# A change to a kernel

A Trainium2 kernel in raw Bass. Each change is traced through the code before it is run; then its result is given, and at the end why.

## The inputs

From the reference program:

~~~python
D_MODEL = 1024
BATCH = 1
SEQ = 512
DEPTH = 1
CTX_LEN = 256
GRID_W = 64
EPS = 1e-6
N_ATTN_HEADS = 8
ATTN_DH = 64
ATTN_DV = 2 * ATTN_DH
ATTN_QK_DIM = N_ATTN_HEADS * 2 * ATTN_DH
ATTN_V_DIM = N_ATTN_HEADS * ATTN_DV
ATTN_SCALE = ATTN_DH ** -0.5
ATTN_QBLOCK = 128
ROPE_THETA = 10000.0
ROPE_AXIS_DIM = ATTN_DH // 2
D_SSD = D_MODEL
SSD_HEADDIM = 64
SSD_HEADS = D_SSD // SSD_HEADDIM
SSD_GROUPS = 4
SSD_HPG = SSD_HEADS // SSD_GROUPS
SSD_STATE = 128
SSD_CONV_W = 3
SSD_CHUNK = 64
XBC_DIM = D_SSD + 2 * SSD_GROUPS * SSD_STATE
IN_SPLITS = (ATTN_QK_DIM, 2 * ATTN_QK_DIM, 2 * ATTN_QK_DIM + ATTN_V_DIM, 2 * ATTN_QK_DIM + ATTN_V_DIM + D_SSD, 2 * ATTN_QK_DIM + ATTN_V_DIM + D_SSD + XBC_DIM, 2 * ATTN_QK_DIM + ATTN_V_DIM + D_SSD + XBC_DIM + 2 * SSD_HEADS)
IN_COLS = IN_SPLITS[-1] + 2 * D_MODEL
N_EXPERTS = 64
EXPERT_FF = 256
SHARED_FF = 256
TOP_K = 8
N_EXPERT_GROUPS = 8
TOPK_GROUPS = 4
ROUTED_SCALE = 2.5
MOE_BLOCK = 128
DEPTH_2 = 2
HEAD_DIM = 64
def setup_inputs(seed=0):
    out = dict(first_inputs(seed))
    for name, value in second_inputs(seed + 1).items():
        if name != "x":
            out[name + "_2"] = value
    return out
def setup_inputs(seed=0):
    import zlib
    import numpy as np
    out = dict(_drawn_inputs(seed))
    spreads = {}
    factors = {'lam_k2': 2.92, 'd_skip': 2.817, 'conv_b_2': 4.95}
    for name, (base, spread) in spreads.items():
        noise = np.random.default_rng([zlib.crc32(name.encode()), seed]).standard_normal(out[name].shape)
        drawn = base * np.exp(spread * noise) if base else spread * noise
        out[name] = jnp.asarray(drawn.astype(out[name].dtype))
    for name, factor in factors.items():
        out[name] = (out[name] * factor).astype(out[name].dtype)
    return out
~~~

## The kernel

This version passes the check below. Parts that the changes do not touch are left out, as marked.

~~~python
import itertools
import numpy as np
import concourse.bass as bass
from concourse import mybir
from contextlib import ExitStack
F32 = mybir.dt.float32
ACT = mybir.ActivationFunctionType
ALU = mybir.AluOpType
AX = mybir.AxisListType.X
P = 128
D = 1024
KD = D // P
SEQ = 512
NT = SEQ // P
CTX = 256
NC = CTX // P
EPS = 1e-6
GW = 512
SLOTS = 2
F32R = mybir.dt.float32r
RAW_SLOTS, PART = 4, 2048
# ... lines 22 to 27 stand in the diff
        self.sem, self.n = sem, 0
    def __call__(self, eng, ins):
        self.n += 1
        ins.then_inc(self.sem, 1)
        eng.wait_ge(self.sem, self.n)
class Ring:
    def __init__(self, buf, landed, used):
# ... lines 35 to 39 left out
class Chip:
    def __init__(self, nc, ctx, t):
# ... lines 42 to 45 left out
        self.ps = ctx.enter_context(nc.psum_tensor("banks", [P, 8, GW], F32))
# ... lines 47 to 56 left out
        self.ring = Ring(self.sb(ctx, "weights", [P, SLOTS, KD * GW]),
                         [self.sem(f"weights_landed{i}") for i in range(SLOTS)], self.sem("weights_used"))
        self.gate = self.sb(ctx, "gate_rows", [P, 2, D])
        self.split = SplitRing(self)
# ... lines 61 to 66 left out
    def sb(self, ctx, name, shape, dt=F32, lined=True):
        if lined and shape[0] == P and int(np.prod(shape[1:])) >= 2 * P:
            self.line_up(ctx)
        self.uid += 1
        start = (self.nc.sbuf_base + 31) // 32 * 32
        tensor = ctx.enter_context(self.nc.sbuf_tensor(f"{name}_{self.uid}", shape, dt))
        self.placed[id(tensor)] = (tensor, name, start, shape)
        return tensor
    def rounded(self, tensor):
        _, name, start, shape = self.placed[id(tensor)]
        self.uid += 1
        return self.nc.alloc_sbuf_tensor_at(f"{name}_r_{self.uid}", shape, F32R, offset=start)
    def over(self, tensor, name, shape, dt, skip=0):
# ... lines 80 to 84 left out
    def sem(self, name):
        self.uid += 1
        s = self.nc.alloc_semaphore(f"{name}_{self.uid}")
        self.sems.append(s)
        return s
# ... lines 90 to 136 left out
        self.kept, self.settled, self.lent = None, False, None
# ... lines 138 to 150 left out
        self.lent = self.highs % 2
# ... lines 152 to 187 left out
    def high(self, c, act):
        if self.high_made:
            self.high_made = False
            return
        n = self.highs
        self.highs += 1
        act.wait_ge(self.landed[n % RAW_SLOTS], self.fill[n])
        if n in self.borrowed:
            act.wait_ge(self.used, self.borrowed[n][1])
        elif n - 2 in self.borrowed:
            act.wait_ge(self.used, n - 3)
        elif n >= 2:
            act.wait_ge(self.used, n - 1)
        z = self.sizes[n]
        c.nc.scalar.activation(self.pair(n)[0][:, 0:z], self.raw[n % RAW_SLOTS][:, 0:z], ACT.Copy).then_inc(self.high_ready, 1)
# ... lines 203 to 210 left out
        high, low = self.pair(n)
# ... lines 212 to 221 left out
def split_stage(c, pairs):
    nc = c.nc
    with ExitStack() as s:
        rounded = c.sem("values_rounded")
        block = s.enter_context(nc.Block())
        @block.scalar
        def _(act):
            for high, _, values in pairs:
                nc.scalar.activation(high, values, ACT.Copy).then_inc(rounded, 1)
        @block.vector
        def _(dve):
            for n, (high, low, values) in enumerate(pairs):
                dve.wait_ge(rounded, n + 1)
# ... lines 235 to 241 left out
        c.split.owed = 0
    c.nc.tensor.matmul(out, lhs[0], rhs[1], start=False, stop=False)
    return c.nc.tensor.matmul(out, lhs[1], rhs[0], start=False, stop=stop)
def warm(c, bank, n):
    for _ in range(n):
        c.nc.tensor.matmul(c.ps[:, bank, 0:P], c.ident[:], c.ident[:], start=True, stop=True)
# ... lines 248 to 314 left out
DH = 64
# ... lines 316 to 318 left out
def dilated_attention(c, triples, pair, tiles):
    nc = c.nc
    J = len(triples)
    with ExitStack() as s:
# ... lines 323 to 382 left out
        def _(act):
            for i in range(J + 4):
                if i < J:
                    act.wait_ge(biased, i + 1)
                    nc.scalar.activation(pr[:, i % 3], pr[:, i % 3], ACT.Exp, bias=nm[:, i % 3:i % 3 + 1],
                                         scale=DH ** -0.5, accum_out=total[:, i % 3:i % 3 + 1]).then_inc(expd, 1)
# ... lines 389 to 427 left out
def project_heads(c, jobs, src, ahead=None, given=None, spare=(), scratch=None, pool_work=None, beside=None, tables=None, late=None, first=None, begun=None, opened=None):
    nc = c.nc
    ready = len(begun.pairs) if begun else 0
# ... lines 431 to 434 left out
    with ExitStack() as s:
# ... lines 436 to 510 left out
        def _(act):
# ... lines 512 to 515 left out
            for i, (job, w) in enumerate(works):
# ... lines 517 to 521 left out
                if w["rope"]:
                    if r >= 2:
                        act.wait_ge(roped, r - 1)
                    nc.scalar.activation(raw[:, r % 2, 0:n], bank, ACT.Copy, scale=w.get("scale", 1.0)).then_inc(rawed, 1)
                    r += 1
                else:
                    if w.get("shape"):
                        bank = w["shape"](bank)
                    nc.scalar.activation(w["out"], bank, ACT.Copy, scale=w.get("scale", 1.0)).then_inc(left, 1)
# ... lines 531 to 533 left out
        def _(dve):
# ... lines 535 to 552 left out
            for i, (job, w) in enumerate(works):
# ... lines 554 to 557 left out
                if w["rope"]:
# ... lines 559 to 562 left out
                    nc.vector.scalar_tensor_tensor(raw_low[:, 0:n], c.ps[0:w["m"], i % 4, 0:n], w.get("scale", 1.0), raw[:, r % 2, 0:n].bitcast(F32), ALU.mult, ALU.subtract).then_inc(lowed, 1)
# ... lines 564 to 571 left out
class Rows:
# ... lines 573 to 577 left out
    def square(self, c, act, t, junk):
        c.nc.scalar.activation(junk, c.x[:, t], ACT.Square, scale=1.0 / 32, accum_out=self.mean[:, t:t + 1]).then_inc(self.squared, 1)
# ... lines 580 to 585 left out
class Turn:
    def __init__(self, c, row, xg, rs, rooted, banks, high, low):
        self.row, self.xg, self.rs, self.rooted, self.banks, self.high, self.low = row, xg, rs, rooted, banks, high, low
        self.weighted, self.turned = c.sem("turn_weighted"), c.sem("turn_turned")
        self.highs, self.lows = c.sem("turn_high"), c.sem("turn_low")
    def weigh(self, c, dve, t):
# ... lines 592 to 595 left out
        c.nc.vector.scalar_tensor_tensor(self.xg[:, t % 2], c.x[:, t], self.rs[:, t:t + 1], self.row, ALU.mult, ALU.mult).then_inc(self.weighted, 1)
    def turn(self, c, pe, t, settle=False):
        pe.wait_ge(self.weighted, t + 1)
# ... lines 599 to 647 left out
        self.c, self.res, self.rows, self.turn = c, res, rows, turn
    def act(self, act):
        c, res, rows, turn = self.c, self.res, self.rows, self.turn
# ... lines 651 to 667 left out
        c, res, rows = self.c, self.res, self.rows
# ... lines 669 to 709 left out
        c, res, rows, turn = self.c, self.res, self.rows, self.turn
# ... lines 711 to 726 left out
        c, res, rows = self.c, self.res, self.rows
# ... lines 728 to 762 left out
class TurnPlain(Turn):
    def weigh(self, c, dve, t):
# ... lines 765 to 767 left out
        c.nc.vector.tensor_scalar(self.xg[:, t % 2], c.x[:, t], self.rs[:, t:t + 1], None, ALU.mult).then_inc(self.weighted, 1)
    def block(self, c, k, t):
        return c.hT[:, k, t * P:(t + 1) * P], c.ps[:, self.banks(t, k // 4), (k % 4) * P:(k % 4 + 1) * P]
    def out_v(self, c, dve, t):
        dve.wait_ge(self.turned, 2 * t + 1)
        for k in range(4):
            to, frm = self.block(c, k, t)
            c.nc.vector.tensor_scalar(to, frm, c.scale2[:, k:k + 1], c.shift2[:, k:k + 1], ALU.mult, ALU.add)
    def out_a(self, c, act, t):
        act.wait_ge(self.turned, 2 * t + 2)
        for k in range(4, KD):
            to, frm = self.block(c, k, t)
# ... lines 780 to 782 left out
        c, res, rows, turn = self.c, self.res, self.rows, self.turn
# ... lines 784 to 812 left out
def final_product(c, pe, res, place, n):
    weights = []
# ... lines 815 to 818 left out
        high, low = weights[hf]
# ... lines 820 to 829 left out
def project_norm(c, w, groups, lhs, gain, scratch, rows_of, ahead, begun, rows_late=None):
# ... lines 831 to 833 left out
        rows, turn = rows_of(s, scratch[1])
# ... lines 835 to 872 left out
def ffn(c, l, big, src, gain, next_rows, ahead, early, store, opened, following):
    nc, t = c.nc, c.t
    w_up, w_down = t["w_up_2"][l], t["w_down_2"][l]
    with ExitStack() as s:
        gT = big.rearrange("p (k n) -> p k n", n=SEQ)
        ready = len(opened.pairs)
# ... lines 879 to 883 left out
        conv, bias = columns[:, 0:3], columns[:, 3]
# ... lines 885 to 904 left out
        own, first, second = (own_high, own_low), (src[0][:, 0:4], src[0][:, 4:8]), (src[1][:, 0:4], src[1][:, 4:8])
# ... lines 906 to 957 left out
        def _(act):
# ... lines 959 to 967 left out
            for f in range(KF + 1):
# ... lines 969 to 972 left out
                if f < KF:
                    for v in range(2):
# ... lines 975 to 978 left out
                        nc.scalar.activation(a[:, f % 2, v], c.ps[:, 2 * (f % 4) + v], ACT.Identity, scale=conv[:, 2, ch:ch + 1],
                                             bias=bias[:, ch:ch + 1]).then_inc(begun, 1)
# ... lines 981 to 1069 left out
class ForgetBeside:
    def __init__(self, c, s, fx, t, lf):
# ... lines 1072 to 1076 left out
        self.ready, self.summed, self.parted = c.sem("forget_ready"), c.sem("forget_summed"), c.sem("forget_parted")
    def sp(self, sp):
# ... lines 1079 to 1082 left out
        sp.dma_start(self.bf[:], t["b_f_2"].unsqueeze(0).to_broadcast([P, B_HEADS])).then_inc(self.landed, 16)
        sp.dma_start(fx.pick[:], t["pick"]).then_inc(self.landed, 16)
    def pe(self, pe, i, left):
# ... lines 1086 to 1091 left out
        if i == 5:
            pe.wait_ge(self.ready, 5)
# ... lines 1094 to 1098 left out
    def act(self, act, i):
        c, fx = self.c, self.fx
        if i == 3:
            act.wait_ge(self.ready, 1)
            c.nc.scalar.activation(fx.e, fx.e, ACT.Exp, scale=-1.0).then_inc(self.ready, 1)
            act.wait_ge(self.ready, 2)
            c.nc.scalar.activation(fx.e, fx.e, ACT.Ln, bias=1.0).then_inc(self.ready, 1)
# ... lines 1106 to 1108 left out
    def dve(self, dve, i, left):
        c, fx, lf = self.c, self.fx, self.lf
        if i == 2:
# ... lines 1112 to 1116 left out
            c.nc.vector.scalar_tensor_tensor(fx.e, fx.z, -1.0, fx.z, ALU.mult, ALU.max).then_inc(self.ready, 1)
        if i == 4:
            dve.wait_ge(self.ready, 3)
            for n in (0, 2):
                c.nc.vector.scalar_tensor_tensor(lf[:, :, n * B_HEADS:(n + 1) * B_HEADS], fx.z, 0.0, fx.e, ALU.min, ALU.subtract).then_inc(self.ready, 1)
# ... lines 1122 to 1163 left out
def fox(c, t, room):
# ... lines 1165 to 1169 left out
    own = slice(0, DH), slice(DH, P)
# ... lines 1171 to 1281 left out
def block2(c, out, y_dram, acc):
    nc, t = c.nc, c.t
    gains = t["norm_gains_2"]
    def row(sp, dst, src, landed):
        sp.dma_start(dst, src.to_broadcast([P, D])).then_inc(landed, 16)
# ... lines 1287 to 1290 left out
    with ExitStack() as s2:
        kept = [c.over(acc, f"weight_part{i}", [P, PART], F32R, i * PART) for i in range(2)]
        kept += [c.sb(s2, f"weight_part{i}", [P, PART], F32R) for i in range(2, 4)]
        c.split.kept = kept if c.split.highs % 2 else kept[2:4] + kept[0:2]
        rows = c.sb(s2, "norm_rows", [P, 2, D])
# ... lines 1296 to 1316 left out
        with ExitStack() as s:
            plain = c.sb(s, "oT_parts", [P, 2, KA, SEQ])
            rounded = c.rounded(plain)
# ... lines 1320 to 1322 left out
            with ExitStack() as sa:
# ... lines 1324 to 1354 left out
                for cc in range(4):
                    own = slice(cc * P, (cc + 1) * P)
# ... lines 1357 to 1437 left out
        c.split.kept = None
# ... lines 1439 to 1486 left out
SSD_H, SSD_G, SSD_P = 16, 4, 64
# ... lines 1488 to 1530 left out
def front(c, h, hc, low, lowc, lam, cond, subln, ssd_gain, yT, xt, btok, bT, cT, taps, bias, loads, conv_first):
    nc, t = c.nc, c.t
    flat = lambda a: a[:].rearrange("p a b -> p (a b)")
    with ExitStack() as s:
# ... lines 1535 to 1556 left out
        silud = c.sem("cond_silu")
# ... lines 1558 to 1561 left out
        done, rowed, columned, ready = c.sem("ada_done"), c.sem("ada_rows"), c.sem("ada_columns"), c.sem("ada_ready")
# ... lines 1563 to 1569 left out
        def place(i, z):
            to, tile = dst[i]
            return to[:, 4 * z:4 * z + 4, tile * P:(tile + 1) * P]
        @block.sync
        def _(sp):
# ... lines 1575 to 1587 left out
            sp.dma_start(lv, t["lambdas"].unsqueeze(0).to_broadcast([P, 4, 64])).then_inc(lambda_in, 16)
# ... lines 1589 to 1593 left out
        def _(pe):
# ... lines 1595 to 1611 left out
            def columns_of(i):
                pe.wait_ge(rowed, i + 1)
                if i >= 2:
                    pe.wait_ge(ready, i - 1)
# ... lines 1616 to 1618 left out
            pe.wait_ge(silud, 1)
# ... lines 1620 to 1636 left out
        def _(act):
            def square(i):
                if i:
                    act.wait_ge(summed, i)
                nc.scalar.activation(sq, src[i], ACT.Square, scale=1.0 / 32, accum_out=ss[:, i:i + 1]).then_inc(summed, 1)
# ... lines 1642 to 1644 left out
            def high(k):
                m = mcol[k // 4][:, :, k % 4]
                nc.scalar.activation(h[0][:, k], low[:, k], ACT.Identity, scale=m[:, 0, 0:1], bias=m[:, 1, 0:1]).then_inc(highs, 1)
                nc.scalar.activation(hc[0][:, k], lowc[:, k], ACT.Identity, scale=m[:, 0, 1:2], bias=m[:, 1, 1:2]).then_inc(highs, 1)
            act.wait_ge(columns_in, 16)
            nc.scalar.activation(cond[:], columns[:, COND:COND + 16].rearrange("p (k w) -> p k w", w=2), ACT.Silu).then_inc(silud, 1)
# ... lines 1651 to 1662 left out
            act.wait_ge(ready, 2)
# ... lines 1664 to 1668 left out
            act.wait_ge(ready, 4)
# ... lines 1670 to 1680 left out
        def _(dve):
            L = lambda ins: c.vlink(dve, ins)
            def scale(i):
# ... lines 1684 to 1695 left out
            def column(i):
                kind, half = 1 - i % 2, i // 2
                m = mcol[half][:, i % 2]
                at = ADA_B + 8 * kind + 4 * half
                dve.wait_ge(columned, i + 1)
                b = columns[:, at:at + 4].unsqueeze(2).to_broadcast([P, 4, 2])
                ps = c.ps[:, 2 + i % 2, 0:8].rearrange("p (k w) -> p k w", w=2)
                if kind:
                    g = columns[:, PRE_MIX + 4 * half:PRE_MIX + 4 * half + 4].unsqueeze(2).to_broadcast([P, 4, 2])
                    L(nc.vector.tensor_tensor(m, ps, b, ALU.add))
                    nc.vector.scalar_tensor_tensor(m, m, 1.0, g, ALU.add, ALU.mult).then_inc(ready, 1)
                else:
                    nc.vector.tensor_tensor(m, ps, b, ALU.add).then_inc(ready, 1)
# ... lines 1709 to 1749 left out
            dve.wait_ge(ready, 2)
# ... lines 1751 to 1762 left out
            dve.wait_ge(ready, 4)
# ... lines 1764 to 1768 left out
def ssd(c, s0, w_in, h, hc, xt, yT, drow, first):
    nc, t = c.nc, c.t
    HG = SSD_H // SSD_G
    GP = HG * SSD_P
    bT = c.sb(s0, "B_T", [P, SSD_G, CTX + SEQ])
    cT = c.sb(s0, "C_T", [P, SSD_G, SEQ])
    dt = c.sb(s0, "dt", [P, TC, 2 * SSD_H])
    da = c.sb(s0, "dt_a", [P, TC, 2 * SSD_H])
    tri = c.sb(s0, "triangles", [P, 5, P])
    LE, GT, GE, LT, ONES = range(5)
    ex = c.sb(s0, "decays", [P, TC, 6 * SSD_H])
# ... lines 1780 to 1783 left out
    column = lambda n: plan_of_rows[:, P + n:P + n + 1]
    IS_LOW, MOVES, STAYS, OWN, ONE = 0, 1, 5, 9, 11
# ... lines 1786 to 1789 left out
    def z_step(pe, g, tile, k):
        if g not in z_weights:
            z_weights[g] = [a.rearrange("p (k n) -> p k n", n=GP) for a in c.split.take(pe)]
        at = (g * NT + tile) * GP
        return mm3(c, early_z[:, at:at + GP], [a[:, k, tile * P:(tile + 1) * P] for a in h], [a[:, k] for a in z_weights[g]], k == 0, k == KD - 1)
    with ExitStack() as s:
        btok = c.sb(s, "B_tokens", [P, TC, SSD_G * P], lined=False)
        with ExitStack() as b:
            taps = c.sb(b, "taps", [P, 3, 16])
            bias = c.sb(b, "conv_bias", [P, 16])
            arow = c.sb(b, "a_row", [P, 2 * SSD_H])
            dbias = c.sb(b, "dt_bias", [P, 2 * SSD_H])
            spare = c.rounded(hs[1])
            c.split.kept = [spare[:, n] for n in range(NT)]
            def loads(sp, landed):
                sp.dma_start(arow[:], t["a_log"].rearrange("a d h -> a (d h)").to_broadcast([P, 2 * SSD_H])).then_inc(landed, 16)
                sp.dma_start(dbias[:], t["dt_bias"].rearrange("a d h -> a (d h)").to_broadcast([P, 2 * SSD_H])).then_inc(landed, 16)
                sp.dma_start(tri[:], t["tri"].rearrange("a p n -> p a n")).then_inc(landed, 16)
                sp.dma_start(drow[:], t["d_skip"].to_broadcast([P, SSD_H])).then_inc(landed, 16)
                sp.dma_start(plan_of_rows[:], t["exponent"]).then_inc(landed, 16)
                return 5
            first(btok, bT, cT, taps, bias, loads, conv_tiles(w_in))
            conv_project(c, w_in, h, hc, xt, bT, cT, btok, taps, bias, yT[:].rearrange("p k n -> p (k n)"))
            xparts = c.rounded(c.x)[:].rearrange("p t d -> p (t d)")
            exponents = xparts[:, PART:2 * PART].rearrange("p (t h n) -> p t h n", t=NT, h=HG)
            building_r = xparts[:, PART:PART + SEQ]
            building = building_r.bitcast(F32)
            sums = bT[0:96, :, 0:P]
# ... lines 1818 to 1823 stand in the diff
                c.split.buffers(c, bb)
                first_z = c.split.highs + 1
                in_place = [c.rounded(c.ring.buf)[:].rearrange("p s n -> p (s n)")[:, n * PART:(n + 1) * PART] for n in range(RAW_SLOTS)]
                high_rooms = [xparts[:, 0:PART], c.rounded(c.gate)[:].rearrange("p t d -> p (t d)")]
                for n in range(SSD_G):
                    at = first_z + n
# ... lines 1830 to 1841 left out
                def _(pe):
                    w = c.split.take(pe)
                    for bank, parts, n in ((3, hc, CTX), (2, h, SEQ)):
                        for k in range(KD):
                            last = mm3(c, c.ps[0:2 * SSD_H, bank, 0:n], [a[:, k * 32:(k + 1) * 32] for a in w], [a[:, k] for a in parts], k == 0, k == KD - 1)
# ... lines 1847 to 1854 left out
                    for half in range(2):
                        out = c.ps[:, 1 + half, 0:18 * SSD_H].rearrange("p (t n) -> p t n", t=3)
# ... lines 1857 to 1870 left out
                def _(act):
# ... lines 1872 to 1875 left out
                    for n, (bank, a, z1) in enumerate(((3, 0, CTX), (2, CTX, CTX + SEQ))):
                        act.wait_ge(across, n + 1)
                        nc.scalar.activation(raw[:, a:z1], c.ps[0:2 * SSD_H, bank, 0:z1 - a], ACT.Copy).then_inc(rawed, 1)
                    act.wait_ge(step, 2)
                    nc.scalar.activation(dt[:], dt[:], ACT.Exp, scale=-1.0).then_inc(step, 1)
                    act.wait_ge(step, 3)
                    nc.scalar.activation(dt[:], dt[:], ACT.Ln, bias=1.0).then_inc(step, 1)
                    act.wait_ge(step, 6)
                    nc.scalar.activation(z[:], z[:], ACT.Ln).then_inc(step, 1)
                    for n in range(2):
                        act.wait_ge(summed, n + 1)
                        nc.scalar.activation(ex[:, 3 * n:3 * n + 3], c.ps[:, 1 + n, 0:18 * SSD_H], ACT.Exp)
# ... lines 1888 to 1890 left out
                def _(dve):
# ... lines 1892 to 1896 left out
                    c.vlink(dve, nc.vector.tensor_tensor(z[:], c.ps[:, 0, 0:TC * 32].rearrange("p (t h) -> p t h", h=32),
                                                         dbias[:].unsqueeze(1).to_broadcast([P, TC, 32]), ALU.add))
# ... lines 1899 to 1902 left out
                    nc.vector.tensor_tensor(da[:], dt[:], arow[:].unsqueeze(1).to_broadcast([P, TC, 32]), ALU.mult).then_inc(step, 1)
                    nc.vector.tensor_scalar(z[:], dt[:], TINY, None, ALU.max).then_inc(step, 1)
        c.split.kept = None
        units = [(tile, g) for pair in ((0, 2), (1, 3)) for tile in range(NT) for g in pair]
        heads4 = lambda a: a.rearrange("p (h q) -> p h q", q=SSD_P)
        def rows_of(i):
            tile, g = units[i]
            return xt[:, tile + NC, g * GP:(g + 1) * GP]
        with ExitStack() as b:
            wt = [ex[:, :, n:n + 16] for n in (16, 48)]
            xw = c.sb(b, "x_weighted", [P, 2, D], lined=False)
            weighted = [c.sem(f"st_weighted{i}") for i in range(2)]
            outer = c.sem("st_outer")
            wt_ready = c.sem("st_weights")
            kept = c.sem("st_kept")
            termed, rounded, split = c.sem("st_terms"), c.sem("st_terms_rounded"), c.sem("st_terms_split")
            z_half = c.sem("st_z_half")
            block = b.enter_context(nc.Block())
            plan = []
            for n in range(5):
                plan.append((0, n, max(n - 1, 0), max(n - 2, 0) if n else None))
                plan.append((1, (1, 0, 5, 4, 3)[n], (3, 3, 2, 1, 0)[n], (None, 3, 3, 2, 1)[n]))
            def weighs(i):
                d, ch, _, _ = plan[i]
                return xw[:, i % 2], xt[:, ch], wt[d][:, ch]
            @block.scalar
            def _(act):
# ... lines 1930 to 1967 stand in the diff
                        nc.gpsimd.tensor_copy(masks[:, ONES], c.ident[:])
            @block.tensor
            def _(pe):
                nc.tensor.matmul(c.ps[:, 7], pick, sums, start=True, stop=True).then_inc(termed, 1)
                left = z_steps[DT_Z + KD:]
                for i, (d, ch, _, _) in enumerate(plan):
                    if i:
                        for g, tile, k in left[ST_Z * (i - 1):ST_Z * i]:
                            if (g, tile, k) == (1, 2, 0):
                                pe.wait_ge(split, 1)
# ... lines 1978 to 1984 stand in the diff
                        last = nc.tensor.matmul(c.ps[:, 2 * (i % 2) + g // 2, (g % 2) * GP:(g % 2 + 1) * GP],
# ... lines 1986 to 1991 stand in the diff
                for d in range(2):
                    nc.vector.tensor_tensor(wt[d], dt[:, :, 16 * d:16 * d + 16], wt[d], ALU.mult).then_inc(wt_ready, 1)
                for i, (d, ch, to, frm) in enumerate(plan):
                    if i >= 2:
                        dve.wait_ge(kept, i - 1)
                    new = hs[d][:, to]
                    psum = c.ps[:, 2 * (i % 2):2 * (i % 2) + 2].rearrange("p b n -> p (b n)")
                    if frm is None:
                        dve.wait_ge(outer, i + 1)
                        nc.vector.tensor_copy(new, psum).then_inc(kept, 1)
                    else:
                        L(nc.vector.tensor_tensor(new.rearrange("p (h q) -> p h q", q=SSD_P), hs[d][:, frm].rearrange("p (h q) -> p h q", q=SSD_P),
# ... lines 2004 to 2022 stand in the diff
        skipped = c.sem("so_skip")
        mixed = c.sem("so_mixed")
        diag = c.sem("so_diagonal")
        ready = c.sem("so_ready")
        z_done = c.sem("so_z")
        silud = c.sem("so_silu")
        gated = c.sem("so_gated")
        squared = c.sem("so_squared")
        lifted = c.sem("so_lifted")
        rooted = c.sem("so_rooted")
        block = s.enter_context(nc.Block())
        U = len(units)
        late = [g >= 2 for _, g in units]
# ... lines 2036 to 2042 stand in the diff
                    if i >= 2:
                        pool.wait_ge(ready, i - 1)
                    nc.gpsimd.tensor_tensor(heads4(skip[i % 2]), heads4(rows_of(i)), drow[:, HG * g:HG * (g + 1)].unsqueeze(2).to_broadcast([P, HG, SSD_P]),
                                            ALU.mult).then_inc(skipped, 1)
                j = i - 2
                if j < 0:
# ... lines 2049 to 2051 left out
                nc.gpsimd.tensor_scalar(rs[:, at], rs[:, at], EPS, None, ALU.add).then_inc(lifted, 1)
                pool.wait_ge(lifted, j + 1)
                nc.gpsimd.tensor_tensor(rs[:, at], rs[:, at], c.half[:, 0:1], ALU.pow).then_inc(rooted, 1)
        @block.tensor
        def _(pe):
            for i in range(U + 1):
                if i < U:
# ... lines 2059 to 2079 stand in the diff
                    last.then_inc(done, 1)
                if i:
                    j = i - 1
                    b = 4 * (j % 2)
                    pe.wait_ge(mixed, j + 1)
                    for hd in range(HG):
                        last = nc.tensor.matmul(c.ps[:, b, GP + hd * SSD_P:GP + (hd + 1) * SSD_P], E[:, j % 3, 0, hd],
                                                rows_of(j)[:, hd * SSD_P:(hd + 1) * SSD_P], start=True, stop=True)
                    last.then_inc(diag, 1)
                if i < U and late[i]:
                    if tile == 0:
                        w = [a.rearrange("p (k n) -> p k n", n=GP) for a in c.split.take(pe)]
                    pe.wait_ge(expd, i + 1)
                    for k in range(KD):
                        last = mm3(c, c.ps[:, 4 * (i % 2) + 1, 0:GP], [a[:, k, tok] for a in h], [a[:, k] for a in w], k == 0, k == KD - 1)
                    last.then_inc(z_done, 1)
            pe.wait_ge(ready, U - 1)
            warm(c, 3, 14)
        @block.scalar
        def _(act):
            def square(j):
                act.wait_ge(gated, j + 1)
# ... lines 2102 to 2111 stand in the diff
                act.wait_ge(decayed, i + 1)
                nc.scalar.activation(E[:, i % 3].rearrange("p d h n -> p (d h n)"), c.ps[:, b + 1:b + 3].rearrange("p b n -> p (b n)"), ACT.Exp).then_inc(expd, 1)
                if i >= 2:
                    square(i - 2)
                if i == 4:
                    c.split.high(c, act)
                if late[i]:
                    n = lates(i)
                    act.wait_ge(z_done, n + 1)
                    nc.scalar.activation(sz[n % 2], c.ps[:, b + 1, 0:GP], ACT.Silu).then_inc(silud, 1)
# ... lines 2122 to 2124 left out
        def _(dve):
            L = lambda ins: c.vlink(dve, ins)
            def norm(j):
                dve.wait_ge(rooted, j + 1)
                nc.vector.tensor_scalar(rows_of(j), rows_of(j), rs[:, j:j + 1], None, ALU.mult)
            c.split.low(c, dve)
            for i in range(U + 1):
                j = i - 1
                if i:
# ... lines 2134 to 2136 left out
                    if j:
                        dve.wait_ge(ready, j)
                    for d in range(2):
                        last = nc.vector.tensor_tensor(heads4(off[:, d * GP:(d + 1) * GP]), heads4(c.ps[:, 4 * (j % 2) + 3, d * GP:(d + 1) * GP]),
                                                       ex[:, ch, 32 * d + HG * g:32 * d + HG * (g + 1)].unsqueeze(2).to_broadcast([P, HG, SSD_P]), ALU.mult)
                    L(last)
# ... lines 2143 to 2158 stand in the diff
                        gate = sz[lates(j) % 2]
                    else:
# ... lines 2161 to 2166 stand in the diff
                norm(j)
def exponent_rows():
    sel = np.zeros((P, EXPONENT_COLUMNS), np.float32)
    for r in range(P):
        g, d, side, part, hd = r // 32, r // 16 % 2, r // 8 % 2, r // 4 % 2, r % 4
        sign = 1.0 if (d == 0) == (side == 0) else -1.0
        sel[32 * d + 16 * d + 4 * g + hd, r] = sign
        if side:
            sel[64 + 16 * d + 4 * g + hd, r] = 1.0
        sel[r, P] = -float(part)
        for other in range(4):
            sel[r, P + 1 + other] = float(side == 0 and hd == other)
            sel[r, P + 5 + other] = float(side == 1 and hd == other)
# ... lines 2180 to 2183 left out
def z_tiles(w_in):
    GP = D // SSD_G
    return [[(KD, GP, cols(w_in, Z0 + g * GP, GP))] for g in range(SSD_G)]
def conv_tiles(w_in):
    return [[(KD, P, cols(w_in, XBC0 + n * P, P))] for n in range(16)]
def dt_tiles(w_in):
    return [[(KD, 2 * SSD_H, cols(w_in, DT0, 2 * SSD_H))]]
def conv_project(c, w_in, h, hc, xt, bT, cT, btok, taps, bias, scratch):
    nc = c.nc
    N = 16
    ALL = CTX + SEQ
    parts = lambda i: ((0, CTX), (CTX, ALL)) if i < 12 else ((CTX, ALL),)
    with ExitStack() as s:
# ... lines 2197 to 2202 left out
        silud = c.sem("cp_silu")
# ... lines 2204 to 2207 left out
        def bank(i, a):
            return c.ps[:, 2 + i % 2, 0:CTX] if a == 0 else c.ps[:, i % 2]
# ... lines 2210 to 2216 left out
        def _(pe):
            for i in range(N + 1):
# ... lines 2219 to 2226 left out
                if i and i - 1 < 12:
                    j = i - 1
                    pe.wait_ge(silud, j + 1)
# ... lines 2230 to 2240 left out
        def _(act):
            c.split.high(c, act)
            for i in range(N + 2):
                if i + 1 < N:
                    c.split.high(c, act)
                if i < N:
                    act.wait_ge(done, i + 1)
                    if i >= 2:
                        act.wait_ge(silud, i - 1)
# ... lines 2250 to 2256 left out
                    nc.scalar.activation(feature(i), ua[:, i % 2, a:], ACT.Silu).then_inc(silud, 1)
# ... lines 2258 to 2346 left out
def diff_units(c, hh, qT, qp, kh, kl, v, o_low, o_parts, lam, gcol, scratch, following, opened):
# ... lines 2348 to 2352 left out
    with ExitStack() as s:
# ... lines 2354 to 2481 left out
        def _(act):
            def take_out(m):
                act.wait_ge(out_turned, m + 1)
                nc.scalar.activation(place(o_low, m), c.ps[:, 7, 3 * P:4 * P], ACT.Copy, scale=gcol[:]).then_inc(out_full, 1)
# ... lines 2486 to 2488 left out
            for i in range(1, U + 6):
# ... lines 2490 to 2504 left out
                if 0 <= j < U:
# ... lines 2506 to 2510 left out
                    nc.scalar.activation(ob[:, j % 3], c.ps[:, 7, 2 * P:3 * P], ACT.Copy, scale=rl[:, j % 4, 0:1]).then_inc(boxed, 1)
                if j >= 3:
                    take_out(j - 3)
                if 0 <= j < U:
                    act.wait_ge(boxed, j + 1)
                    nc.scalar.activation(sq, ob[:, j % 3], ACT.Square, scale=P ** -0.5, accum_out=ss[:, j:j + 1]).then_inc(squared, 1)
# ... lines 2517 to 2547 left out
def merge(c, w_in, h, yT, o_parts, cond, early, opened):
    nc, t = c.nc, c.t
    with ExitStack() as s:
        mT = c.sb(s, "mergedT", [P, KD, SEQ])
        x_back = c.sem("x_back")
        with ExitStack() as b:
# ... lines 2554 to 2568 left out
            gates = c.sem("mg_gates")
# ... lines 2570 to 2575 left out
            STEPS = 4 * KD
# ... lines 2577 to 2588 left out
            def _(pool):
                for j in range(STEPS):
                    if j == 2:
                        for i, kind in enumerate((2, 5)):
                            nc.gpsimd.dma_start(c.gate[:, i], t["b_ada"][:, kind * D:(kind + 1) * D].to_broadcast([P, D])).then_inc(bias_in, 16)
# ... lines 2594 to 2597 left out
                for i, name in enumerate(("g_post_mix", "g_post_ffn")):
                    nc.gpsimd.dma_start(stage[i], t[name].to_broadcast([P, D])).then_inc(post_in, 16)
# ... lines 2600 to 2603 left out
            def _(pe):
# ... lines 2605 to 2614 left out
                for i in range(KD):
                    b0 = 4 * (i % 2)
                    for pair in range(2):
# ... lines 2618 to 2637 left out
                        last.then_inc(gates if pair == 0 else done, 1)
# ... lines 2639 to 2652 left out
            def _(act):
# ... lines 2654 to 2657 left out
                for i in range(KD):
# ... lines 2659 to 2661 left out
                    act.wait_ge(gates, i + 1)
# ... lines 2663 to 2677 left out
            def _(dve):
# ... lines 2679 to 2710 left out
                plan = iter(range(STEPS))
# ... lines 2712 to 2750 left out
EXPERTS, TOP_K, GROUPS, TOP_GROUPS, EF = 64, 8, 8, 4, 256
# ... lines 2752 to 2754 left out
TABLE = MOST_BLOCKS + 8
# ... lines 2756 to 2765 left out
def experts(c, s, h_dram, table, y_dram, acc, early):
# ... lines 2767 to 2775 left out
    lent = c.sb(s, "lent", [P, 5632])
# ... lines 2777 to 2796 left out
    bias, small, iota = carve([E]), carve([64 + 8]), carve([TABLE])
# ... lines 2798 to 2830 left out
        for v, (w, sem) in enumerate(((gate_w, gate_in), (up_w, up_in))):
# ... lines 2832 to 2834 left out
    def ahead(sp):
        for i, m in enumerate((0, 3, 4)):
            sp.dma_start(tri[:, i], t["tri"][m]).then_inc(landed, 16)
        sp.dma_start(bias, t["router_bias"].to_broadcast([P, E])).then_inc(landed, 16)
        sp.dma_start(pay, t["payload"]).then_inc(landed, 16)
        sp.dma_start(small, t["rank"].to_broadcast([P, 72])).then_inc(landed, 16)
        sp.dma_start(iota, t["blocks"].to_broadcast([P, TABLE])).then_inc(landed, 16)
# ... lines 2842 to 2851 left out
    tab = c.sb(s, "block_rows", [P, N, 4], I32)
# ... lines 2853 to 2861 left out
    kept, logits_turned, ranked = c.sem("ro_logits_kept"), c.sem("ro_logits_turned"), c.sem("ro_ranked")
# ... lines 2863 to 2865 left out
    sh_up, sh_silud, sh_gated, sh_down, evicted = (c.sem(f"sh_{n}") for n in ("up", "silu", "gated", "down", "evicted"))
# ... lines 2867 to 2871 left out
    up_done, silud, gated = c.sem("up_done"), c.sem("silued"), c.sem("gated")
# ... lines 2873 to 2879 left out
    with ExitStack() as sb:
# ... lines 2881 to 2885 left out
        def _(sp):
# ... lines 2887 to 2899 left out
            def weights(p, b):
# ... lines 2901 to 3040 left out
        def _(pe):
# ... lines 3042 to 3058 left out
            pe.wait_ge(kept, 1)
# ... lines 3060 to 3193 left out
        def _(act):
# ... lines 3195 to 3222 left out
            nc.scalar.activation(by_expert, c.ps[0:E, 0], ACT.Copy).then_inc(kept, 1)
# ... lines 3224 to 3241 left out
            for n in range(N + 1):
# ... lines 3243 to 3246 left out
                if n < N:
# ... lines 3248 to 3252 left out
                    nc.scalar.activation(sl[n % 2][:], c.ps[:, n % 2, 0:EF], ACT.Silu).then_inc(silud, 1)
# ... lines 3254 to 3259 left out
                if n:
# ... lines 3261 to 3268 left out
                    nc.scalar.activation(y[m % 2][:], y_bank, ACT.Copy, scale=tab[:, m, 1:2].bitcast(F32)).then_inc(y_ready, 1)
# ... lines 3270 to 3276 left out
            with act.Fori(0, n, 2) as i:
# ... lines 3278 to 3281 left out
                for p in range(2):
# ... lines 3283 to 3285 left out
                    nc.scalar.activation(y[p][:], c.ps[:, 3 - 3 * p:5 - 3 * p].rearrange("p b n -> p (b n)"), ACT.Copy, scale=give[p][:, 1:2].bitcast(F32)).then_inc(l_y_ready[p], 2)
# ... lines 3287 to 3290 left out
        def _(dve):
# ... lines 3292 to 3311 left out
            for tile in range(NT):
                other = gs[:, tile].unsqueeze(1).to_broadcast([P, GROUPS, GROUPS])
                own = gs[:, tile].unsqueeze(2).to_broadcast([P, GROUPS, GROUPS])
# ... lines 3315 to 3348 left out
            V.tensor_copy(nbw, cnt[:, 1:2].to_broadcast([E, P])).then_inc(blocked, 1)
# ... lines 3350 to 3398 left out
            for n in range(N + 1):
# ... lines 3400 to 3405 left out
                if n < N:
                    dve.wait_ge(silud, n + 1)
# ... lines 3408 to 3434 left out
def combine_norm(c, y_dram, acc, turn, rows, load_row, ahead, room):
    nc = c.nc
    HALF = TOP_K // 2
    with ExitStack() as s:
# ... lines 3439 to 3498 left out
        def _(act):
            def square(t):
# ... lines 3501 to 3503 left out
                nc.scalar.activation(junk[:], acc[:, t], ACT.Square, scale=1.0 / 32, accum_out=mean[:, t:t + 1]).then_inc(squared, 1)
# ... lines 3505 to 3622 left out
~~~

## The check

Each version is built for the chip and then run in the instruction-level simulator with its race detector on. The run must end, and the outputs must be finite and agree with the reference within bounds. A version can fail by a data race, a semaphore race, a deadlock, NaN or inf, wrong values, a read of memory that it has not written, or a refusal by the build. The simulator fills memory that was never written with NaN and refuses most reads of bytes that still belong to an earlier tile. The race detector takes semaphore waits and drains, with what follows from them, as order. Queue order serves between TensorE's matmuls and transposes, except in the row-tile case below; on another engine it does not order a compute instruction's write after an earlier compute instruction's read, whatever the distance. It also counts as data races, when nothing orders them, two engines on one PSUM bank and 32-partition quadrant, reads included; two matmuls from different row tiles of one tiling mode into one bank and quadrant; and two Pool instructions in which different Q7 cores both read or both write the same 16 partitions, the cores being counted from each operand's start partition. A wait on an engine's compute instruction covers its earlier compute instructions. Most reads of SBUF or PSUM bytes last written under another tensor's name are refused, padding included.

## Change 1, to the kernel above

~~~diff
--- before.py
+++ after.py
@@ -22,6 +22,7 @@
 LINE = 256
 EXPONENT_COLUMNS = P + 16
 DT_Z, ST_Z = 16, 6
+POOL_HEADS = 10
 TINY = 1.2e-38
 class Link:
     def __init__(self, sem):
@@ -1818,6 +1819,7 @@
             terms_r = c.rounded(bT)[:, :, P:2 * P]
             terms = terms_r.bitcast(F32)
             masks = c.rounded(tri)
+            own = c.rounded(bT)[:, :, 0:2 * P]
             with ExitStack() as bb:
                 z = c.sb(bb, "z", [P, TC, 2 * SSD_H])
                 raw = c.sb(bb, "dt_raw", [2 * SSD_H, CTX + SEQ])
@@ -1930,38 +1932,44 @@
                 def silu(n):
                     nc.scalar.activation(z_kept[:, n * GW:(n + 1) * GW], c.ps[:, 4 + n], ACT.Silu)
                 act.wait_ge(wt_ready, 2)
-                for i in range(1, len(plan), 2):
+                for i in range(len(plan)):
                     if i >= 2:
                         act.wait_ge(outer, i - 1)
                     to, rows, weights = weighs(i)
-                    for hd in range(SSD_H):
+                    for hd in range(POOL_HEADS, SSD_H):
                         at = slice(hd * SSD_P, (hd + 1) * SSD_P)
                         last = nc.scalar.activation(to[:, at], rows[:, at], ACT.Copy, scale=weights[:, hd:hd + 1])
                     last.then_inc(weighted[1], 1)
-                    if i == 1:
+                    if i == 0:
                         act.wait_ge(termed, 1)
                         nc.scalar.activation(building_r, c.ps[:, 7], ACT.Copy).then_inc(rounded, 1)
-                    if i == 5:
+                    if i == 3:
                         act.wait_ge(split, 1)
                         for hd in range(HG):
                             nc.scalar.activation(exponents[:, :, hd], terms, ACT.Identity, scale=column(MOVES + hd), bias=column(STAYS + hd))
-                act.wait_ge(z_half, 1)
-                act.wait_ge(weighted[0], 2)
-                silu(0)
-                silu(1)
-                c.split.high(c, act)
+                    if i == 4:
+                        for d in range(2):
+                            nc.scalar.activation(own[:, :, d * P:(d + 1) * P], terms, ACT.Identity, scale=column(OWN + d), bias=column(ONE + d))
+                    if i == 6:
+                        act.wait_ge(z_half, 1)
+                        act.wait_ge(weighted[0], 4)
+                        silu(0)
+                        silu(1)
+                    if i == 7:
+                        c.split.high(c, act)
                 act.wait_ge(z_half, 2)
                 silu(2)
                 silu(3)
             @block.gpsimd
             def _(pool):
                 pool.wait_ge(wt_ready, 2)
-                for i in range(0, len(plan), 2):
+                for i in range(len(plan)):
                     if i >= 2:
                         pool.wait_ge(outer, i - 1)
                     to, rows, weights = weighs(i)
-                    nc.gpsimd.tensor_tensor(to.rearrange("p (h q) -> p h q", q=SSD_P), rows.rearrange("p (h q) -> p h q", q=SSD_P),
-                                            weights.unsqueeze(2).to_broadcast([P, SSD_H, SSD_P]), ALU.mult).then_inc(weighted[0], 1)
+                    n = POOL_HEADS
+                    nc.gpsimd.tensor_tensor(heads4(to[:, 0:n * SSD_P]), heads4(rows[:, 0:n * SSD_P]), weights[:, 0:n].unsqueeze(2).to_broadcast([P, n, SSD_P]),
+                                            ALU.mult).then_inc(weighted[0], 1)
                     if i == 2:
                         nc.gpsimd.tensor_scalar(masks[:, GT], tri[:, GT], NEG, None, ALU.mult)
                         nc.gpsimd.tensor_scalar(masks[:, GE], tri[:, LT], NEG, None, ALU.mult)
@@ -1978,7 +1986,8 @@
                             last = z_step(pe, g, tile, k)
                             if k == KD - 1 and tile == NT - 1:
                                 last.then_inc(z_half, 1)
-                    pe.wait_ge(weighted[i % 2], i // 2 + 1)
+                    for made in weighted:
+                        pe.wait_ge(made, i + 1)
                     if i >= 2:
                         pe.wait_ge(kept, i - 1)
                     for g in range(SSD_G):
@@ -1986,6 +1995,8 @@
                                                 btok[:, ch, g * P:(g + 1) * P], xw[:, i % 2, g * GP:(g + 1) * GP], start=True, stop=True)
                     last.then_inc(outer, 1)
                 assert len(left) <= ST_Z * (len(plan) - 1)
+                pe.wait_ge(kept, len(plan) - 1)
+                warm(c, 0, 12)
             @block.vector
             def _(dve):
                 L = lambda ins: c.vlink(dve, ins)
@@ -2004,19 +2015,17 @@
                                                   ex[:, ch, 64 + 16 * d:80 + 16 * d].unsqueeze(2).to_broadcast([P, SSD_H, SSD_P]), ALU.mult))
                         dve.wait_ge(outer, i + 1)
                         nc.vector.tensor_tensor(new, new, psum, ALU.add).then_inc(kept, 1)
-                    if i == 2:
+                    if i == 1:
                         dve.wait_ge(rounded, 1)
                         nc.vector.scalar_tensor_tensor(terms_r, building.rearrange("p (t n) -> p t n", n=P), column(IS_LOW),
                                                        c.ps[:, 7].rearrange("p (t n) -> p t n", n=P), ALU.mult, ALU.add).then_inc(split, 1)
     with ExitStack() as s:
         E = c.sb(s, "decays_of_pairs", [P, 3, 2, HG, P])
-        own = c.sb(s, "exponent_weights", [P, 2, NT, P], F32R)
+        gates = c.sb(s, "silu_and_skip", [P, 4, GP])
         off = c.sb(s, "from_states", [P, 2 * GP])
         rs = c.sb(s, "z_rstd", [P, SSD_G * NT])
-        lent = [bT[:, i, 0:CTX] for i in range(SSD_G)]
-        sz, skip = lent[0:2], lent[2:4]
+        sz, skip = [gates[:, n] for n in (0, 1)], [gates[:, n] for n in (2, 3)]
         sq = c.sb(s, "squares", [P, GP])
-        built = c.sem("so_exponents_built")
         decayed = c.sem("so_exponents")
         done = c.sem("so_products")
         expd = c.sem("so_exp")
@@ -2036,7 +2045,6 @@
         lates = lambda i: sum(late[0:i])
         @block.gpsimd
         def _(pool):
-            pool.wait_ge(built, 1)
             for i in range(U + 2):
                 if i < U:
                     tile, g = units[i]
@@ -2059,21 +2067,19 @@
                     tile, g = units[i]
                     b = 4 * (i % 2)
                     block_rows = slice(32 * g, 32 * g + 32)
-                    if i >= 2:
-                        pe.wait_ge(ready, i - 1)
-                        if lates(i - 1):
-                            pe.wait_ge(silud, lates(i - 1))
+                    if i >= 2 and lates(i - 1):
+                        pe.wait_ge(silud, lates(i - 1))
                     tok = slice(tile * P, (tile + 1) * P)
                     for d, m in ((0, GT), (1, GE)):
                         nc.tensor.matmul(c.ps[:, b + 1 + d].rearrange("p (h n) -> p h n", n=P), masks[:, ONES], masks[:, m:m + 1].to_broadcast([P, HG, P]),
                                          start=True, stop=False)
-                    if i == 0:
-                        pe.wait_ge(built, 1)
                     for d in range(2):
-                        last = nc.tensor.matmul(c.ps[:, b + 1 + d], own[block_rows, d, tile], exponents[block_rows, tile].rearrange("p h n -> p (h n)"),
+                        last = nc.tensor.matmul(c.ps[:, b + 1 + d], own[block_rows, tile, d * P:(d + 1) * P], exponents[block_rows, tile].rearrange("p h n -> p (h n)"),
                                                 start=False, stop=True)
                     last.then_inc(decayed, 1)
                     nc.tensor.matmul(c.ps[:, b, 0:P], bT[:, g, CTX + tile * P:CTX + (tile + 1) * P], cT[:, g, tok], start=True, stop=True)
+                    if i >= 2:
+                        pe.wait_ge(ready, i - 1)
                     for d in range(2):
                         last = nc.tensor.matmul(c.ps[:, b + 3, d * GP:(d + 1) * GP], cT[:, g, tok], hs[d][:, tile, g * GP:(g + 1) * GP],
                                                 start=True, stop=True)
@@ -2102,10 +2108,6 @@
                 if j:
                     act.wait_ge(squared, j)
                 nc.scalar.activation(sq[:], rows_of(j), ACT.Square, scale=1.0 / 16, accum_out=rs[:, j:j + 1]).then_inc(squared, 1)
-            for d in range(2):
-                last = nc.scalar.activation(own[:, d], terms, ACT.Identity, scale=column(OWN + d), bias=column(ONE + d))
-            last.then_inc(built, 1)
-            act.wait_ge(built, 1)
             for i in range(U):
                 tile, g = units[i]
                 b = 4 * (i % 2)
@@ -2143,16 +2145,14 @@
                     L(nc.vector.tensor_tensor(off[:, 0:GP], off[:, 0:GP], off[:, GP:], ALU.add))
                     dve.wait_ge(skipped, j + 1)
                     L(nc.vector.tensor_tensor(off[:, 0:GP], off[:, 0:GP], skip[j % 2], ALU.add))
+                    dve.wait_ge(diag, j + 1)
+                    nc.vector.tensor_tensor(rows_of(j), off[:, 0:GP], c.ps[:, 4 * (j % 2), GP:2 * GP], ALU.add).then_inc(ready, 1)
                 if i < U:
                     dve.wait_ge(expd, i + 1)
                     L(nc.vector.tensor_tensor(E[:, i % 3, 0], E[:, i % 3, 0], E[:, i % 3, 1], ALU.add))
                     dve.wait_ge(done, i + 1)
                     nc.vector.tensor_tensor(E[:, i % 3, 0], E[:, i % 3, 0], c.ps[:, 4 * (i % 2), 0:P].unsqueeze(1).to_broadcast([P, HG, P]), ALU.mult).then_inc(mixed, 1)
-                if i >= 4:
-                    norm(i - 4)
                 if i:
-                    dve.wait_ge(diag, j + 1)
-                    nc.vector.tensor_tensor(rows_of(j), off[:, 0:GP], c.ps[:, 4 * (j % 2), GP:2 * GP], ALU.add).then_inc(ready, 1)
                     dve.wait_ge(ready, j + 1)
                     if late[j]:
                         dve.wait_ge(silud, lates(j) + 1)
@@ -2161,6 +2161,8 @@
                         at = (g * NT + tile) * GP
                         gate = z_kept[:, at:at + GP]
                     nc.vector.tensor_tensor(rows_of(j), rows_of(j), gate, ALU.mult).then_inc(gated, 1)
+                if i >= 4:
+                    norm(i - 4)
                 if i == 5:
                     c.split.low(c, dve)
             for j in range(U - 3, U):
~~~

### Trace

1. The hunks, in order.
 - `POOL_HEADS = 10` is a new constant.
 - `own = c.rounded(bT)[:, :, 0:2 * P]` is a new F32R name over `bT`, columns 0:256 of each of the 4 groups. It replaces the tensor "exponent_weights".
 - The ACT state loop goes from odd trips to all 10, on heads 10..15. The term rounding moves to i=0, the exponents to i=3, the new `own` writes to i=4, `silu(0)` and `silu(1)` to i=6 and `split.high` to i=7.
 - The Pool loop covers all 10 trips, heads 0..9.
 - PE waits on both `weighted` semaphores to i+1, and a `warm(c, 0, 12)` is added on bank 0 after `kept` 9.
 - The DVE split of terms moves from i=2 to i=1.
 - In the output block, `gates` holds `sz` and `skip`, and `built` is removed with its waits.
 - In the PE output loop, the `ready` wait moves below the exponent and score matmuls, and `own` is indexed by tile and d.
 - DVE moves the `ready` add before the E work and `norm` to after the gating.

2. Weighting halves. Pool writes `to[:, 0:640]` and ACT writes columns 640:1024 of `xw[:, i % 2]`, so the two do not overlap. At i=0 PE waits for 1 on each semaphore, at i=4 for 5, at i=9 for 10. Each engine increments once a trip, so the counts reach 10. From i=2 both writers wait `outer` i-1, which is the matmul of trip i-2 on the same slot. Closed.

3. Could the new order deadlock? ACT at i=0 waits `termed` 1, from PE's first matmul, which precedes the plan loop. DVE at i=1 waits `rounded` 1, which ACT issues after its trip 0 weighting. `split` is incremented by DVE at the end of trip 1, which needs `outer` 2. That needs weighting 2 on both engines, which neither holds back. ACT at i=3 waits `split` 1 after weighting trip 3. At i=6 ACT waits `z_half` 1 after it has incremented `weighted[1]` for trip 6. PE steps 6 `z` products per trip; where the first `z_half` falls depends on `z_steps`, whose construction is left out. Nothing printed makes a cycle certain.

4. The bytes under `own`. `terms_r = c.rounded(bT)[:, :, P:2 * P]` and `own` d=1 is `own[:, :, P:2*P]`: the same bytes, 128 columns in each group. `own` d=0 is columns 0:128, where `sums = bT[0:96, :, 0:P]` lies. PE read `sums` for `termed`, which ACT awaited at i=0, so the d=0 overwrite is ordered after that read. PE later reads `bT[:, g, CTX + ...]`, columns 256 and up, outside `own`. As to names: `terms` was last written by DVE under `terms_r` when read, and `own` is read by PE only under its own name. Names close.

5. Are the reads of `terms` ordered before d=1 writes them? At i=3 ACT issues four activations reading `terms`, none with an increment. At i=4 ACT waits `outer` 3, the matmul of trip 2, whose own wait was `weighted[1]` 3. That increment belongs to ACT's trip 2, before the exponents. ACT then weights trip 4 and issues
 `nc.scalar.activation(own[:, :, d * P:(d + 1) * P], terms, ...)`
for d=0 and then d=1. The d=0 instruction reads `terms`; d=1 writes those bytes next, with no wait between. The d=1 instruction's own in-place read is element for element and does no harm. The reads by d=0 and by the four exponent activations have no semaphore between them and the write. On ACT, queue order does not count as ordering a write after an earlier read in this check. This is an unordered pair on every schedule: a finding.

6. Does some later wait rescue it? A wait would have to lie between the reads and the d=1 write on ACT. The only one is `outer` 3 at the head of i=4, traced above to stop at trip 2. It does not cover trip 3's exponents, nor could it cover d=0.

7. Removal of `built`. Its waits stood before PE's use of `own`, before ACT's loop over the units and before Pool's first `skip` write, which then landed in `bT`. `skip` now lies in `gates`, so Pool needs no such wait. PE's read of `own` falls in a new block after ACT's writes; what the `Block` exit orders is not printed, and the exponents cross the same boundary.

8. Moved `ready` wait in the output block. At unit i, b = 4*(i % 2). For i=2, b=0, PE issues the exponent matmuls into banks 1 and 2. ACT's Exp of unit 0 read those; PE in trip 1 waited `mixed` 1, which DVE increments after `expd` 1. Those banks close.

9. Next comes the score matmul into `c.ps[:, b, 0:P]`, bank 0, now above `pe.wait_ge(ready, i - 1)`. Who else uses bank 0? DVE's add for j=0 reads `c.ps[:, 4 * (j % 2), GP:2 * GP]`, bank 0, columns 256:512, after `diag` 1, and increments `ready` to 1. PE issued that diagonal product in trip 1 after `mixed` 1. Between it and unit 2's score matmul stands no wait on `ready`, and none on `silud` either: `lates(1)` is 0, since units 0 and 1 have g=0 and 2, so late is False then True and `lates(1)` = 0. `mixed` 1 came from DVE's trip 0, before its trip 1 add. The late `z` product in trip 1 waits `expd` 2, an ACT event at unit 1 not tied to that add (`square` starts at i=2).

10. So PE may write bank 0 while DVE reads it, on all quadrants. The Trainium skill's PSUM page says that disjoint columns of one bank and quadrant still collide between two engines. Later units repeat it: at i=4 the last `mixed` awaited is 3, DVE's trip 2, whereas the add for j=2 comes in its trip 3. A `silud` wait there reaches ACT's silu of an earlier unit, not that add. A second fault of the same kind.

11. The other DVE moves. `off` is rewritten in trip i after `ready` j, so the earlier add is done. `norm(i - 4)` after gating waits `rooted`, which follows the square of that unit. The moved add reads `off` after a linked instruction. These hold. The `warm` into bank 0 follows `kept` 9, so DVE's trip 8 read of banks 0 and 1 is past; trip 9 uses banks 2 and 3. Space falls by 4 KiB for `own` and rises by 4 KiB for `gates` per partition, leaving it equal.

12. Weighing. Step 5 comes first in execution: the write of `own` d=1 over `terms` after unordered ACT reads, on every schedule. Step 9 is a PSUM bank conflict of PE and DVE in the following block. Both are data races, and the deadlock question found nothing. The forecast is a data race, first at ACT's `own` writes in trip 4.

Verdict before the run: it fails with a data race (chance of passing: 4 in 100).

### Result

The version failed with a data race.

~~~text
PsumBankConflict: PSUM bank conflict (core 0): PE WRITE(banks) and the earlier DVE READ(banks) both use PSUM bank 0, partitions 0-31, and nothing orders them: the earlier instruction is DVE instruction #190 and engine PE is only synchronized with DVE instructions through #185.
Prior Instruction I-2928 : DVE TensorTensor wait:S[so_diagonal_132]>=1 out=[dt.float32@x_ssd_39_set+2048:[[6144, 128], [1, 256]]] in=[dt.float32@from_states_123_set:[[512, 128], [1, 256]], dt.float32@banks_set+256:[[4096, 128], [1, 256]]] op=AluOpType.add  update:S[so_ready_133]++1
Current Instruction I-2422 :  PE Matmult out=[dt.float32@banks_set:[[4096, 128], [1, 128]]] in=[dt.float32@C_T_41_set+128:[[2048, 128], [1, 128]], dt.float32@B_T_40_set+384:[[3072, 128], [1, 128]]] start_tensor_calc=True stop_tensor_calc=True tile_size=(128, 128) tile_position=(0, 0) 
~~~

## Why change 1 failed

Another version passed the same check. Against the failing version:

~~~diff
--- before.py
+++ after.py
@@ -2077,9 +2077,9 @@
                         last = nc.tensor.matmul(c.ps[:, b + 1 + d], own[block_rows, tile, d * P:(d + 1) * P], exponents[block_rows, tile].rearrange("p h n -> p (h n)"),
                                                 start=False, stop=True)
                     last.then_inc(decayed, 1)
-                    nc.tensor.matmul(c.ps[:, b, 0:P], bT[:, g, CTX + tile * P:CTX + (tile + 1) * P], cT[:, g, tok], start=True, stop=True)
                     if i >= 2:
                         pe.wait_ge(ready, i - 1)
+                    nc.tensor.matmul(c.ps[:, b, 0:P], bT[:, g, CTX + tile * P:CTX + (tile + 1) * P], cT[:, g, tok], start=True, stop=True)
                     for d in range(2):
                         last = nc.tensor.matmul(c.ps[:, b + 3, d * GP:(d + 1) * GP], cT[:, g, tok], hs[d][:, tile, g * GP:(g + 1) * GP],
                                                 start=True, stop=True)
~~~

At i=2, b is 0, and PE issues the score matmul into `c.ps[:, b, 0:P]`, bank 0, before `pe.wait_ge(ready, i - 1)`. DVE's add for j=0 reads `c.ps[:, 4 * (j % 2), GP:2 * GP]`, the same bank. Its `ready` increment tells PE that it is done; `mixed` 2, which DVE increments after the add, would cover it too, but PE awaits that only after unit 2's score matmul.

In trip 1 PE awaits `mixed` 1, from DVE's trip 0, and issues the diagonal products. The add waits for those (`so_diagonal_132` >= 1) in DVE's trip 1. No other PE wait before the score matmul covers the add. The operands fit: `C_T` +128 and `B_T` +384 are tile 1, g=0, which is unit 2. I-2422 therefore writes bank 0 unordered with I-2928's read.

In the earlier kernel `pe.wait_ge(ready, i - 1)` stood ahead of all of unit i's matmuls and protected the bank. The repair puts that wait ahead of the score matmul again, leaving only the exponent matmuls, in banks b+1 and b+2, before it. This is a cure: the write follows the read.

The deciding rule is in the message and on the Trainium skill's PSUM page: two engines must not be in one bank and quadrant together, even at disjoint columns. If they overlap, a chip raises `PSUM_COLLISION` and the reader mostly gets wrong data. That was not run.

The trace in hindsight. A wrong cause was ranked first, although steps 9 and 10 name the reported pair exactly: bank 0, unit 2's score matmul, the add for j=0, `ready` 1.

Step 12's forecast is false where it says "first at ACT's `own` writes in trip 4". The run passed ACT's `own` writes and reported the PE and DVE pair in the next block. The passing version keeps step 5's lines unchanged and was accepted. Step 5 is therefore false as "a finding" for this check; its wait count (`outer` 3 is trip 2) recounts correctly, and why the detector accepted the pair is not shown.

Step 3 leaned on the unprinted `z_steps` and step 7 on the unprinted `Block` exit. The pass settles both for the simulator.

To carry over. When a wait is moved below some matmuls, list every PSUM bank that those matmuls write and every other engine's read of the same bank, disjoint columns included, and find the remaining wait that covers each read.
